# A change to a kernel

A Trainium2 kernel in Tile for eight cores. Each change is traced through the code before it is run; then its result is given, and at the end why.

## The inputs

From the reference program:

~~~python
D_MODEL = 1024
BATCH = 1
SEQ = 512
DEPTH = 1
D_MIX = D_MODEL
N_HEADS = 8
N_KV_HEADS = 2
HEAD_DIM = 64
D_ATTN = N_HEADS * HEAD_DIM
D_KV = N_KV_HEADS * HEAD_DIM
WINDOW = 128
BLOCK = 128
D_GMLP = D_MIX - D_ATTN
CHUNK = 128
N_GMLP_GROUPS = 8
GMLP_GROUP_DIM = D_GMLP // N_GMLP_GROUPS
D_IN = D_ATTN + 2 * D_KV + 2 * D_GMLP
N_EXPERTS = 16
CAPACITY_FACTOR = 2
D_FF_EXPERT = 2816
EPS = 1e-6
MASK_VALUE = -1e30
kernel_name = "hymba_ec_hybrid_encoder_block"
_drawn_inputs = setup_float32
def setup_float32(seed: int = 0) -> dict:
    key = jax.random.key(0)
    ks = jax.random.split(key, 24)
    nrm = jax.random.normal
    L, D = DEPTH, D_MODEL
    return {
        "x": nrm(ks[0], (BATCH, SEQ, D), jnp.float32),
        "c": nrm(ks[1], (BATCH, D), jnp.float32),
        "w_ada": nrm(ks[2], (L, D, 6 * D), jnp.float32) * (0.5 * D ** -0.5),
        "b_ada": 0.01 * nrm(ks[3], (L, 6 * D), jnp.float32),
        "norm_pre_mix": 1.0 + 0.1 * nrm(ks[4], (L, D), jnp.float32),
        "norm_post_mix": 1.0 + 0.1 * nrm(ks[5], (L, D), jnp.float32),
        "w_in": nrm(ks[6], (L, D, D_IN), jnp.float32) * D ** -0.5,
        "sink": 0.5 * nrm(ks[7], (L, N_HEADS), jnp.float32),
        "sgu_ln_g": 1.0 + 0.1 * nrm(ks[8], (L, D_GMLP), jnp.float32),
        "sgu_ln_b": 0.01 * nrm(ks[9], (L, D_GMLP), jnp.float32),
        "w_s": nrm(ks[10], (L, N_GMLP_GROUPS, CHUNK, CHUNK), jnp.float32) * CHUNK ** -0.5,
        "b_s": 1.0 + 0.1 * nrm(ks[11], (L, N_GMLP_GROUPS, CHUNK), jnp.float32),
        "norm_out_attn": 1.0 + 0.1 * nrm(ks[12], (L, D_ATTN), jnp.float32),
        "norm_out_gmlp": 1.0 + 0.1 * nrm(ks[13], (L, D_GMLP), jnp.float32),
        "w_out": nrm(ks[14], (L, D_MIX, D), jnp.float32) * D_MIX ** -0.5,
        "norm_pre_ffn": 1.0 + 0.1 * nrm(ks[15], (L, D), jnp.float32),
        "norm_post_ffn": 1.0 + 0.1 * nrm(ks[16], (L, D), jnp.float32),
        "w_router": nrm(ks[17], (L, D, N_EXPERTS), jnp.float32) * D ** -0.5,
        "w_gate": nrm(ks[18], (L, N_EXPERTS, D, D_FF_EXPERT), jnp.float32) * D ** -0.5,
        "w_up": nrm(ks[19], (L, N_EXPERTS, D, D_FF_EXPERT), jnp.float32) * D ** -0.5,
        "w_down": nrm(ks[20], (L, N_EXPERTS, D_FF_EXPERT, D), jnp.float32) * D_FF_EXPERT ** -0.5,
    }
def setup_float32(seed=0):
    import zlib
    import numpy as np
    out = dict(_drawn_inputs(seed))
    spreads = {}
    factors = {'sink': 6.305, 'sgu_ln_b': 17.039}
    for name, (base, spread) in spreads.items():
        noise = np.random.default_rng([zlib.crc32(name.encode()), seed]).standard_normal(out[name].shape)
        drawn = base * np.exp(spread * noise) if base else spread * noise
        out[name] = __import__('jax').numpy.asarray(drawn.astype(out[name].dtype))
    for name, factor in factors.items():
        out[name] = (out[name] * factor).astype(out[name].dtype)
    return out
def setup_inputs():
    return {k: jnp.asarray(v).astype(jnp.bfloat16) for k, v in setup_float32(0).items()}
~~~

## The kernel

This version passes the check below.

~~~python
import ml_dtypes
import numpy as np
import concourse.bass as bass
from concourse import mybir
from concourse.masks import make_identity
_A3 = ("core_a", "core_b", "hbm")
_GROUPS = [list(range(8))]
def input_shard_spec():
    return {
        "w_ada": (None, None, _A3),
        "b_ada": (None, _A3),
        "sink": (None, _A3),
        "sgu_ln_g": (None, _A3),
        "sgu_ln_b": (None, _A3),
        "w_s": (None, _A3, None, None),
        "b_s": (None, _A3, None),
        "norm_out_attn": (None, _A3),
        "norm_out_gmlp": (None, _A3),
        "w_gate": (None, _A3, None, None),
        "w_up": (None, _A3, None, None),
        "w_down": (None, _A3, None, None),
    }
def kernel(tc, ins, outs):
    nc = tc.nc
    bf, f32 = mybir.dt.bfloat16, mybir.dt.float32
    AF = mybir.ActivationFunctionType
    OP = mybir.AluOpType
    AX = mybir.AxisListType
    EPS = 1e-6
    PE, V, S, G = nc.tensor, nc.vector, nc.scalar, nc.gpsimd
    out = outs[0]
    tab_np = np.zeros((8, 3, 16, 2, 128), ml_dtypes.bfloat16)
    for r in range(8):
        for e in range(2):
            tab_np[r, :, 2 * r + e, e, :] = 1.0
    sel_tab = nc.inline_tensor(tab_np.reshape(8, 48, 2, 128), name="sel_tab")
    slope_tab = nc.inline_tensor(
        np.array([[-(2.0 ** -(r + 1))] for r in range(8)], np.float32), name="slope_tab"
    )
    def mm(o, l, r, start=True, stop=True):
        return PE.matmul(o, lhsT=l, rhs=r, start=start, stop=stop)
    def bc(ap, shape):
        return ap.to_broadcast(shape)
    def exchange(*sends):
        with tc.collective(replica_groups=_GROUPS, shared_outs=[d for d, _, _ in sends], sems=len(sends)) as cc:
            incs = [cc.remote_dma_broadcast_einops(d, s, remote_sem=sem, **p)
                    for sem, (d, s, p) in zip(cc.sems, sends)]
            for sem, inc, (d, _, _) in zip(cc.sems, incs, sends):
                cc.wait_inc(sem, inc, acquire=[d])
    BLK = 8192
    ET = mybir.EngineType
    with (
        tc.sbuf_pool(name="const", bufs=1) as cp,
        tc.sbuf_pool(name="big", bufs=1) as bp,
        tc.tile_pool(name="ps", bufs=1, space=bass.MemoryType.PSUM) as pp,
        tc.manual_schedule(engines={ET.PE, ET.Activation, ET.DVE}),
    ):
        uid = [0]
        def ps(tag, shape, dt=f32):
            uid[0] += 1
            return pp.tile(shape, dt, name=f"ps{tag}{uid[0]}", tag=f"ps{tag}", bufs=2)
        def sm(shape, dt=f32, name="t"):
            uid[0] += 1
            return cp.tile(shape, dt, name=f"{name}{uid[0]}")
        def at(off, shape, dt, name):
            uid[0] += 1
            return bp.tile(shape, dt, name=f"{name}{uid[0]}", offset=off)
        class Arena:
            def __init__(self, blk, nblk):
                self.off, self.end = blk * BLK, (blk + nblk) * BLK
            def __call__(self, shape, dt, name):
                n = int(np.prod(shape[1:])) * (2 if dt == bf else 4)
                n = (n + 31) // 32 * 32
                t = at(self.off, shape, dt, name)
                self.off += n
                assert self.off <= self.end, (name, self.off - self.end)
                return t
        early, mids = Arena(10, 7), Arena(17, 2)
        att, tok = Arena(19, 3), Arena(19, 3)
        LATE = 22 * BLK
        dum = sm([128, 1], f32, "dum")
        V.memset(dum[:], 0.0)
        dumo = sm([128, 1], f32, "dumo")
        def preload(func):
            S.activation(dumo[:], dum[:], func)
        identb = sm([128, 128], bf, "identb")
        make_identity(nc, identb[:])
        identf = sm([128, 128], f32, "identf")
        make_identity(nc, identf[:])
        onesb = sm([128, 128], bf, "onesb")
        G.memset(onesb[:], 1.0)
        negh = sm([128, 4], f32, "negh")
        G.memset(negh[:], -0.5)
        epst = sm([128, 1], f32, "epst")
        G.memset(epst[:], EPS)
        blk2 = sm([128, 2], bf, "blk2")
        G.memset(blk2[:], 0.0)
        G.memset(blk2[0:64, 0:1], 1.0)
        G.memset(blk2[64:128, 1:2], 1.0)
        tri = sm([128, 128], bf, "tri")
        G.affine_select(out=tri[:], in_=onesb[:], pattern=[[1, 128]], compare_op=OP.is_gt,
                        fill=0.0, base=0, channel_multiplier=-1)
        iot = sm([128, 64], f32, "iot")
        G.iota(iot[:], pattern=[[1, 64]], base=0, channel_multiplier=0,
               allow_small_or_imprecise_dtypes=True)
        dist = att([128, 384], f32, "dist")
        G.iota(dist[:], pattern=[[1, 384]], base=-128, channel_multiplier=-1,
               allow_small_or_imprecise_dtypes=True)
        pair = sm([128, 128], f32, "pair")
        G.tensor_tensor(out=pair[:, 0:64], in0=identf[:, 0:64], in1=identf[:, 64:128], op=OP.add)
        G.tensor_copy(pair[:, 64:128], pair[:, 0:64])
        def rstd_pool(dst, src, inv_n):
            V.tensor_scalar(out=dst, in0=src, scalar1=inv_n, scalar2=EPS, op0=OP.mult, op1=OP.add)
            G.tensor_tensor(out=dst, in0=dst, in1=negh[:, 0:dst.shape[-1]], op=OP.pow)
        def rstd_act(dst, src, inv_n):
            S.activation(dst, src, AF.Sqrt, bias=epst[:], scale=inv_n)
            V.reciprocal(dst, dst)
        queue = []
        WINDOW = 2.1
        def load(dst, src, us):
            d = nc.sync.dma_start(out=dst, in_=src)
            acc = 0.0
            for name, t in reversed(queue):
                if acc >= WINDOW:
                    tc.add_manual_dep(d.ins, name,
                                      mybir.DependencyInfo(mybir.DependencyClass.Sync, mybir.DependencyReason.DATA),
                                      reason="bound the DMA backlog")
                    break
                acc += t
            queue.append((d.ins.name, us))
        cpar = sm([8, 128], bf, "cpar")
        rows = lambda t, p=128: t[0].rearrange("(k p) -> k p", p=p)
        S.dma_start(out=cpar[:], in_=rows(ins["c"]))
        par1 = sm([14, 128], bf, "par1")
        S.dma_start(out=par1[0:6], in_=rows(ins["b_ada"]))
        S.dma_start(out=par1[6:14], in_=rows(ins["norm_pre_mix"]))
        par2 = sm([25, 128], bf, "par2")
        S.dma_start(out=par2[0:8], in_=rows(ins["norm_post_mix"]))
        S.dma_start(out=par2[8:16], in_=rows(ins["norm_pre_ffn"]))
        S.dma_start(out=par2[16:24], in_=rows(ins["norm_post_ffn"]))
        preload(AF.Silu)
        G.dma_start(out=par2[24:25, 0:64], in_=ins["norm_out_attn"][:, :])
        G.dma_start(out=par2[24:25, 64:128], in_=ins["norm_out_gmlp"][:, :])
        snkb = sm([128, 1], bf, "snkb")
        G.dma_start(out=snkb[:], in_=ins["sink"][0].partition_broadcast(128))
        bs = sm([1, 128], bf, "bs")
        G.dma_start(out=bs[:], in_=ins["b_s"][0])
        ws = sm([128, 128], bf, "ws")
        lng = sm([128, 64], bf, "lng")
        lnb = sm([128, 64], bf, "lnb")
        rtr = sm([128, 8, 16], bf, "rtr")
        wada = early([128, 8, 768], bf, "wada")
        wav = ins["w_ada"][0].rearrange("(k p) n -> p k n", p=128)
        for i in range(4):
            load(wada[:, 2 * i:2 * i + 2], wav[:, 2 * i:2 * i + 2], 1.2)
        x = early([128, 4, 1024], bf, "x")
        xv = ins["x"][0].rearrange("(a p) d -> p a d", p=128)
        for a in range(4):
            load(x[:, a], xv[:, a], 0.8)
        spid = nc.sync.partition_id()
        win = early([128, 8, 320], bf, "win")
        wiv = ins["w_in"][0].rearrange("(k p) n -> p k n", p=128)
        kvp = spid // 4
        for i, off in enumerate((spid * 64, kvp * 64 + 512, kvp * 64 + 640, spid * 64 + 768, spid * 64 + 1280)):
            load(win[:, :, 64 * i:64 * i + 64], wiv[:, :, bass.ds(off, 64)], 0.73)
        slope = sm([128, 1], f32, "slope")
        load(slope[:], slope_tab[bass.ds(spid, 1), :].squeeze(0).partition_broadcast(128), 0.05)
        CH = [(512 * i, 512) for i in range(5)] + [(2560, 256)]
        ring = [0]
        wt = {}
        def slot(shape, name):
            n = int(np.prod(shape[1:])) * 2
            if ring[0] + n > 22 * BLK:
                ring[0] = 0
            t = at(ring[0], shape, bf, name)
            ring[0] += n
            return t
        def stream():
            def down_piece(i, piece):
                c0, n = CH[i]
                nj, w = n // 128, 1024 if piece is None else 512
                for e in range(2):
                    t = slot([128, nj, w], f"wd{e}{i}{piece}")
                    wt["d", e, i, piece] = t
                    v = ins["w_down"][0, e, c0:c0 + n].rearrange("(p j) d -> p j d", j=nj)
                    if piece is None:
                        for j in range(nj):
                            load(t[:, j], v[:, j], 0.79)
                            yield
                    else:
                        tv = t[:].rearrange("p j (h c) -> p j h c", h=2)
                        v = v.rearrange("p j (h q c) -> q p j h c", h=2, q=2)[piece]
                        for j in range(0, nj, 2):
                            load(tv[:, j:j + 2], v[:, j:j + 2], 0.79)
                            yield
            for i in range(7):
                if i < 6:
                    c0, n = CH[i]
                    for m, w in (("g", ins["w_gate"]), ("u", ins["w_up"])):
                        for e in range(2):
                            t = slot([128, 8, n], f"w{m}{e}{i}")
                            v = w[0, e].rearrange("(k p) f -> p k f", p=128)
                            wt[m, e, i] = t
                            for k in range(0, 8, 2):
                                load(t[:, k:k + 2], v[:, k:k + 2, c0:c0 + n], 0.79 * n / 512)
                                yield
                if i:
                    yield from down_piece(i - 1, None if i < 4 else 0)
            for i in (3, 4, 5):
                yield from down_piece(i, 1)
        stream_it = stream()
        def feed(n):
            for _ in range(n):
                next(stream_it, None)
        feed(3)
        load(ws[:], ins["w_s"][0, 0], 0.1)
        feed(3)
        load(lng[:], ins["sgu_ln_g"][0].partition_broadcast(128), 0.1)
        feed(3)
        load(lnb[:], ins["sgu_ln_b"][0].partition_broadcast(128), 0.1)
        feed(22)
        load(rtr[:], ins["w_router"][0].rearrange("(k p) n -> p k n", p=128), 0.1)
        feed(3)
        sel = sm([48, 2, 128], bf, "sel")
        load(sel[:], sel_tab[bass.ds(spid, 1)].rearrange("o a b c -> (o a) b c"), 0.05)
        feed(3)
        xrow = sm([128, 512], bf, "xrow")
        for h in range(2):
            load(xrow[64 * h:64 * h + 64], ins["x"][0, bass.ds(spid * 64, 64), 512 * h:512 * h + 512], 0.2)
            feed(1 + h)
        wout = at(LATE, [128, 8, 1024], bf, "wout")
        for i in range(2):
            v = ins["w_out"][0, 512 * i:512 * i + 512].rearrange("(r p) n -> p r n", p=64)
            for r in range(0, 8, 2):
                load(wout[64 * i:64 * i + 64, r:r + 2], v[:, r:r + 2], 0.8)
        msk = att([128, 384], f32, "msk")
        absd = att([128, 384], f32, "absd")
        V.scalar_tensor_tensor(out=absd[:], in0=dist[:], scalar=-1.0, in1=dist[:], op0=OP.mult, op1=OP.max)
        V.tensor_scalar(out=msk[:], in0=absd[:], scalar1=128.0, scalar2=-1e30, op0=OP.is_gt, op1=OP.mult)
        pt = ps("C", [128, 8], bf)
        PE.transpose(pt[:], cpar[:], identb[0:8, 0:8])
        sil = sm([128, 8], f32, "sil")
        S.activation(sil[:], pt[:], AF.Silu)
        chl = sm([128, 8, 2], bf, "chl")
        V.tensor_copy(chl[:, :, 0], sil[:])
        V.tensor_tensor(out=chl[:, :, 1], in0=sil[:], in1=chl[:, :, 0], op=OP.subtract)
        pt = ps("C", [128, 14], bf)
        PE.transpose(pt[:], par1[:], identb[0:14, 0:14])
        par1T = sm([128, 14], f32, "par1T")
        V.tensor_copy(par1T[:], pt[:])
        bada, npre = par1T[:, 0:6], par1T[:, 6:14]
        pm = ps("A", [128, 6, 2])
        for j in range(6):
            for k in range(8):
                mm(pm[:, j, :], wada[:, k, 128 * j:128 * j + 128], chl[:, k, :], k == 0, k == 7)
        mo = sm([128, 6], f32, "mo")
        V.tensor_tensor(out=mo[:], in0=pm[:, :, 0], in1=bada, op=OP.add)
        V.tensor_tensor(out=mo[:], in0=pm[:, :, 1], in1=mo[:], op=OP.add)
        modT = sm([128, 8, 6], f32, "modT")
        exchange((modT[:], mo[:], dict(repeat="R p f -> S p R f")))
        mod = modT[:].rearrange("p r f -> p (r f)")
        shift1, scale1, gate1, shift2, scale2, gate2 = (mod[:, 8 * i:8 * i + 8] for i in range(6))
        xT = early([128, 8, 512], bf, "xT")
        ssq = sm([128, 4], f32, "ssq")
        junk = early([128, 1024], bf, "junk")
        A1 = sm([128, 8], f32, "A1")
        sh = sm([128, 8], bf, "sh")
        for a in range(4):
            pt = ps("C", [128, 8, 128], bf)
            for k in range(8):
                PE.transpose(pt[:, k, :], x[:, a, 128 * k:128 * k + 128], identb[:])
            V.tensor_copy(xT[:, :, 128 * a:128 * a + 128], pt[:])
            if a < 3:
                S.activation(junk[:], x[:, a, :], AF.Square, accum_out=ssq[:, a:a + 1])
        V.scalar_tensor_tensor(out=A1[:], in0=scale1, scalar=1.0, in1=npre, op0=OP.add, op1=OP.mult)
        V.tensor_copy(sh[:], shift1)
        whi = early([128, 8, 320], bf, "whi")
        wlo = early([128, 8, 320], bf, "wlo")
        shb = early([128, 8, 128], bf, "shb")
        G.tensor_copy(shb[:], bc(sh[:].unsqueeze(2), [128, 8, 128]))
        pj = [ps("AB"[a % 2], [128, 320]) for a in range(4)]
        pb = ps("C", [128, 320])
        def proj(k, a):
            mm(pj[a][:], xT[:, k, 128 * a:128 * a + 128], whi[:, k, :], k == 0, False)
            mm(pj[a][:], xT[:, k, 128 * a:128 * a + 128], wlo[:, k, :], False, k == 7)
        for k in range(8):
            S.activation(whi[:, k, :], win[:, k, :], AF.Copy, scale=A1[:, k:k + 1])
            V.scalar_tensor_tensor(out=wlo[:, k, :], in0=win[:, k, :], scalar=A1[:, k:k + 1], in1=whi[:, k, :],
                                   op0=OP.mult, op1=OP.subtract)
            if k < 6:
                for a in range(4):
                    proj(k, a)
            if k == 1:
                for i in range(8):
                    mm(pb[:], shb[:, i, :], win[:, i, :], i == 0, i == 7)
        S.activation(junk[:], x[:, 3, :], AF.Square, accum_out=ssq[:, 3:4])
        bias = early([128, 320], f32, "bias")
        S.activation(bias[:], pb[:], AF.Copy)
        preload(AF.Gelu_apprx_tanh)
        V.scalar_tensor_tensor(out=msk[:], in0=absd[:], scalar=slope[:], in1=msk[:], op0=OP.mult, op1=OP.add)
        r1 = sm([128, 4], f32, "r1")
        rstd_pool(r1[:], ssq[:], 1.0 / 1024)
        for a in range(4):
            for k in (6, 7):
                proj(k, a)
        pt = ps("C", [128, 128], bf)
        PE.transpose(pt[:], ws[:], identb[:])
        wsT = sm([128, 128], bf, "wsT")
        V.tensor_copy(wsT[:], pt[:])
        pt = ps("C", [128, 25], bf)
        PE.transpose(pt[:], par2[:], identb[0:25, 0:25])
        par2T = sm([128, 25], f32, "par2T")
        V.tensor_copy(par2T[:], pt[:])
        npost, npref, npostf, gwo = (par2T[:, a:b] for a, b in ((0, 8), (8, 16), (16, 24), (24, 25)))
        mc = sm([128, 4, 8], f32, "mc")
        G.tensor_tensor(out=mc[:, 0], in0=gate1, in1=npost, op=OP.mult)
        G.tensor_scalar(out=mc[:, 1], in0=scale2, scalar1=1.0, scalar2=None, op0=OP.add)
        G.tensor_tensor(out=mc[:, 1], in0=mc[:, 1], in1=npref, op=OP.mult)
        G.tensor_copy(mc[:, 2], shift2)
        G.tensor_tensor(out=mc[:, 3], in0=gate2, in1=npostf, op=OP.mult)
        mhl = sm([128, 4, 2, 8], bf, "mhl")
        G.tensor_copy(mhl[:, :, 0], mc[:])
        G.tensor_tensor(out=mhl[:, :, 1], in0=mc[:], in1=mhl[:, :, 0], op=OP.subtract)
        qkv = mids([128, 4, 192], bf, "qkv")
        zg = mids([128, 4, 128], f32, "zg")
        gel = mids([128, 4, 128], f32, "gel")
        st = sm([128, 8], f32, "st")
        sqj = sm([128, 64], f32, "sqj")
        ptq = ps("C", [128, 512], bf)
        ptk = ps("C", [128, 512], bf)
        for a in range(4):
            V.scalar_tensor_tensor(out=zg[:, a, :], in0=pj[a][:, 192:320], scalar=r1[:, a:a + 1],
                                   in1=bias[:, 192:320], op0=OP.mult, op1=OP.add)
            V.scalar_tensor_tensor(out=qkv[:, a, :], in0=pj[a][:, 0:192], scalar=r1[:, a:a + 1],
                                   in1=bias[:, 0:192], op0=OP.mult, op1=OP.add)
            S.activation(gel[:, a, 64:128], zg[:, a, 64:128], AF.Gelu_apprx_tanh, accum_out=st[:, a:a + 1])
            PE.transpose(ptq[0:64, 128 * a:128 * a + 128], qkv[:, a, 0:64], identb[:])
            PE.transpose(ptk[0:64, 128 * a:128 * a + 128], qkv[:, a, 64:128], identb[:])
        for a in range(4):
            S.activation(gel[:, a, 0:64], zg[:, a, 0:64], AF.Gelu_apprx_tanh)
            V.scalar_tensor_tensor(out=sqj[:], in0=gel[:, a, 64:128], scalar=1.0, in1=gel[:, a, 64:128],
                                   op0=OP.mult, op1=OP.mult, accum_out=st[:, 4 + a:5 + a])
        feed(28)
        sta = sm([128, 8, 8], f32, "sta")
        exchange((sta[:], st[:], dict(repeat="R p f -> S p R f")))
        snk = sm([128, 1], f32, "snk")
        G.tensor_copy(snk[:], snkb[:])
        qT = att([64, 512], bf, "qT")
        kT = att([64, 512], bf, "kT")
        S.activation(qT[:], ptq[0:64, :], AF.Copy)
        V.tensor_copy(kT[:], ptk[0:64, :])
        preload(AF.Exp)
        po = ps("O", [128, 512])
        span = [(max(0, b - 1), min(4, b + 2)) for b in range(4)]
        width = [(k1 - k0) * 128 for k0, k1 in span]
        pq, sc, pr = [], [], []
        mx, nm, es, den = (sm([128, 4], f32, n) for n in ("mx", "nm", "es", "den"))
        for b, (k0, k1) in enumerate(span):
            pq.append(ps("AB"[b % 2], [128, 384]))
            mm(pq[b][:, :width[b]], qT[:, 128 * b:128 * b + 128], kT[:, 128 * k0:128 * k1])
            sc.append(att([128, 384], f32, "sc"))
            pr.append(att([128, 384], bf, "pr"))
        for b, (k0, k1) in enumerate(span):
            n, j0 = width[b], (k0 - b + 1) * 128
            V.scalar_tensor_tensor(out=sc[b][:, :n], in0=pq[b][:, :n], scalar=0.125, in1=msk[:, j0:j0 + n],
                                   op0=OP.mult, op1=OP.add)
            V.tensor_reduce(out=mx[:, b:b + 1], in_=sc[b][:, :n], axis=AX.X, op=OP.max)
            if b % 2:
                two = slice(b - 1, b + 1)
                V.tensor_scalar(out=nm[:, two], in0=mx[:, two], scalar1=snk[:], scalar2=-1.0, op0=OP.max, op1=OP.mult)
                for q in (b - 1, b):
                    S.activation(sc[q][:, :width[q]], sc[q][:, :width[q]], AF.Exp, bias=nm[:, q:q + 1],
                                 accum_out=den[:, q:q + 1])
                S.activation(es[:, two], nm[:, two], AF.Exp, bias=snk[:])
        pu = ps("C", [128, 512])
        for a in range(4):
            PE.transpose(pu[64:128, 128 * a:128 * a + 128], gel[:, a, 0:64], identf[:])
        uT = mids([128, 512], f32, "uT")
        S.activation(uT[64:128, :], pu[64:128, :], AF.Copy)
        ls = sm([128, 8], f32, "ls")
        lv = sm([128, 4], f32, "lv")
        def norm_p(b0):
            two = slice(b0, b0 + 2)
            V.tensor_tensor(out=den[:, two], in0=den[:, two], in1=es[:, two], op=OP.add)
            V.reciprocal(den[:, two], den[:, two])
            for q in (b0, b0 + 1):
                V.tensor_scalar(out=pr[q][:, :width[q]], in0=sc[q][:, :width[q]], scalar1=den[:, q:q + 1],
                                scalar2=None, op0=OP.mult)
        norm_p(0)
        V.tensor_reduce(out=ls[:], in_=sta[:].rearrange("p r f -> p f r"), axis=AX.X, op=OP.add)
        V.tensor_scalar(out=ls[:], in0=ls[:], scalar1=1.0 / 512, scalar2=None, op0=OP.mult)
        V.tensor_tensor(out=lv[:], in0=ls[:, 0:4], in1=ls[:, 0:4], op=OP.mult)
        V.tensor_tensor(out=lv[:], in0=ls[:, 4:8], in1=lv[:], op=OP.subtract)
        V.tensor_scalar(out=lv[:], in0=lv[:], scalar1=0.0, scalar2=EPS, op0=OP.max, op1=OP.add)
        G.tensor_tensor(out=lv[:], in0=lv[:], in1=negh[:], op=OP.pow)
        norm_p(2)
        vc = mids([128, 4, 64], f32, "vc")
        vn = mids([128, 4, 64], bf, "vn")
        for a in range(4):
            V.scalar_tensor_tensor(out=vc[:, a, :], in0=gel[:, a, 64:128], scalar=ls[:, a:a + 1], in1=lng[:],
                                   op0=OP.subtract, op1=OP.mult)
        for a in range(4):
            V.scalar_tensor_tensor(out=vn[:, a, :], in0=vc[:, a, :], scalar=lv[:, a:a + 1], in1=lnb[:],
                                   op0=OP.mult, op1=OP.add)
        prT = [att([128, 384], bf, "prT") for _ in range(2)]
        snd = mids([128, 8, 132], bf, "snd")
        sqT = mids([128, 512], bf, "sqT")
        pz = ps("B", [128, 512])
        def prob_t(b):
            pt = ps("C", [128, 384], bf)
            for j in range(width[b] // 128):
                PE.transpose(pt[:, 128 * j:128 * j + 128], pr[b][:, 128 * j:128 * j + 128], identb[:])
            S.activation(prT[b % 2][:, :width[b]], pt[:, :width[b]], AF.Copy)
        def pv(b):
            k0, k1 = span[b]
            for j in range(k1 - k0):
                mm(po[0:64, 128 * b:128 * b + 128], qkv[:, k0 + j, 128:192],
                   prT[b % 2][:, 128 * j:128 * j + 128], j == 0, j == k1 - k0 - 1)
        prob_t(0)
        prob_t(1)
        pv(0)
        prob_t(2)
        pv(1)
        prob_t(3)
        pv(2)
        pv(3)
        preload(AF.Sqrt)
        for a in range(4):
            mm(pz[64:128, 128 * a:128 * a + 128], vn[:, a, :], wsT[:], True, False)
            mm(pz[64:128, 128 * a:128 * a + 128], onesb[0:1, 0:64], bs[:], False, True)
        G.memset(snd[64:128, :, 128:132], 0.0)
        ch = lambda t, a, b: t[a:b].rearrange("p (s t) -> p s t", s=8)
        pov = po[0:64, :].rearrange("p (s t) -> p s t", s=8)
        S.activation(snd[0:64, :, 0:64], pov, AF.Copy, scale=gwo[0:64])
        S.activation(sqT[0:64], po[0:64, :], AF.Square)
        V.tensor_tensor(out=uT[64:128, :], in0=pz[64:128, :], in1=uT[64:128, :], op=OP.mult)
        V.scalar_tensor_tensor(out=snd[0:64, :, 64:128], in0=pov, scalar=gwo[0:64], in1=snd[0:64, :, 0:64],
                               op0=OP.mult, op1=OP.subtract)
        S.activation(sqT[64:128], uT[64:128, :], AF.Square)
        S.activation(snd[64:128, :, 0:64], ch(uT, 64, 128), AF.Copy, scale=gwo[64:128])
        V.scalar_tensor_tensor(out=snd[64:128, :, 64:128], in0=ch(uT, 64, 128), scalar=gwo[64:128],
                               in1=snd[64:128, :, 0:64], op0=OP.mult, op1=OP.subtract)
        pst = ps("C", [64, 8, 2])
        for s in range(8):
            mm(pst[:, s, :], sqT[:, 64 * s:64 * s + 64], blk2[:])
        V.tensor_copy(snd[0:64, :, 128:130], pst[:])
        V.tensor_tensor(out=snd[0:64, :, 130:132], in0=pst[:], in1=snd[0:64, :, 128:130], op=OP.subtract)
        att2 = Arena(19, 3)
        att2.off = att.off
        hbs = [att2([128, 16, 64], bf, "hb") for _ in range(3)]
        rcv = tok([128, 8, 132], bf, "rcv")
        exchange((rcv[:], snd[:], dict(rearrange="R p S w -> S p R w")))
        feed(8)
        def spread(i, hb):
            G.tensor_copy(hb[:], bc(mhl[:, i].rearrange("p a k -> p (a k)").unsqueeze(2), [128, 16, 64]))
        def row(hb, r, eng):
            p = ps("A", [128, 512])
            for k in range(8):
                h, c = k // 4, 128 * (k % 4)
                for i in range(2):
                    mm(p[64 * h:64 * h + 64, c:c + 128], hb[:, 8 * i + k, :], identb[:], i == 0, i == 1)
            if eng is S:
                S.activation(r[:], p[:], AF.Copy)
            else:
                V.tensor_copy(r[:], p[:])
            return r
        g1r, a2r, s2r = (tok([128, 512], f32, n) for n in ("g1r", "a2r", "s2r"))
        for i, (r, eng) in enumerate(((g1r, S), (a2r, V), (s2r, S))):
            spread(i, hbs[i])
            row(hbs[i], r, eng)
        o1 = tok([128, 512], f32, "o1")
        sq = tok([128, 512], f32, "sq")
        tst = sm([128, 4], f32, "tst")
        S.activation(sq[:], xrow[:], AF.Square, accum_out=tst[:, 3:4])
        rs = sm([64, 2], f32, "rs")
        V.tensor_reduce(out=rs[:], in_=rcv[0:64, :, 128:132].rearrange("p r (i f) -> p f r i", i=2),
                        axis=AX.XY, op=OP.add)
        pn = ps("C", [128, 2])
        mm(pn[:], pair[0:64, :], rs[:])
        rag = sm([128, 2], f32, "rag")
        rstd_act(rag[:], pn[:], 1.0 / 512)
        pw = [ps("O", [128, 512]) for _ in range(2)]
        for r in range(8):
            for i in range(2):
                for s in range(2):
                    for h in range(2):
                        q = slice(64 * s, 64 * s + 64)
                        mm(pw[s][64 * h:64 * h + 64, :], rcv[q, r, 64 * i:64 * i + 64],
                           wout[q, r, 512 * h:512 * h + 512], r == 0 and i == 0, r == 7 and i == 1)
        S.activation(o1[:], pw[0][:], AF.Copy, scale=rag[:, 0:1])
        V.scalar_tensor_tensor(out=o1[:], in0=pw[1][:], scalar=rag[:, 1:2], in1=o1[:], op0=OP.mult, op1=OP.add)
        ag = tok([128, 512], f32, "ag")
        x1 = sm([128, 512], f32, "x1")
        S.activation(sq[:], o1[:], AF.Square, accum_out=tst[:, 0:1])
        V.tensor_tensor(out=ag[:], in0=o1[:], in1=g1r[:], op=OP.mult)
        S.activation(sq[:], ag[:], AF.Square, accum_out=tst[:, 1:2])
        V.scalar_tensor_tensor(out=x1[:], in0=ag[:], scalar=2.0, in1=xrow[:], op0=OP.mult, op1=OP.mult,
                               accum_out=tst[:, 2:3])
        pn = ps("C", [128, 4])
        mm(pn[:], pair[:], tst[:])
        rr = sm([128, 4], f32, "rr")
        pc = sm([128, 4], f32, "pc")
        S.activation(rr[:, 0:1], pn[:, 0:1], AF.Sqrt, bias=epst[:], scale=1.0 / 1024)
        V.tensor_copy(pc[:], pn[:])
        V.reciprocal(rr[:, 0:1], rr[:, 0:1])
        V.scalar_tensor_tensor(out=rr[:, 2:3], in0=pc[:, 1:2], scalar=rr[:, 0:1], in1=pc[:, 2:3], op0=OP.mult, op1=OP.add)
        V.scalar_tensor_tensor(out=rr[:, 2:3], in0=rr[:, 2:3], scalar=rr[:, 0:1], in1=pc[:, 3:4], op0=OP.mult, op1=OP.add)
        S.activation(rr[:, 1:2], rr[:, 2:3], AF.Sqrt, bias=epst[:], scale=1.0 / 1024)
        V.scalar_tensor_tensor(out=x1[:], in0=ag[:], scalar=rr[:, 0:1], in1=xrow[:], op0=OP.mult, op1=OP.add)
        V.reciprocal(rr[:, 1:2], rr[:, 1:2])
        preload(AF.Exp)
        h2h = tok([128, 512], bf, "h2h")
        h2l = tok([128, 512], bf, "h2l")
        hT = tok([128, 2, 512], bf, "hT")
        hp = [ps("C", [128, 512], bf) for _ in range(2)]
        hs = [slice(0, 256), slice(256, 512)]
        for w in hs:
            V.scalar_tensor_tensor(out=o1[:, w], in0=x1[:, w], scalar=rr[:, 1:2], in1=a2r[:, w],
                                   op0=OP.mult, op1=OP.mult)
            V.tensor_tensor(out=o1[:, w], in0=o1[:, w], in1=s2r[:, w], op=OP.add)
            S.activation(h2h[:, w], o1[:, w], AF.Copy)
        for w in hs:
            V.tensor_tensor(out=h2l[:, w], in0=o1[:, w], in1=h2h[:, w], op=OP.subtract)
        for i, t in enumerate((h2h, h2l)):
            for c in range(4):
                PE.transpose(hp[i][:, 128 * c:128 * c + 128], t[:, 128 * c:128 * c + 128], identb[:])
        S.activation(hT[:, 0], hp[0][:], AF.Copy)
        V.tensor_copy(hT[:, 1], hp[1][:])
        pl = ps("A", [64, 16])
        for i in range(2):
            for k in range(8):
                o = 128 * (k % 4) + 64 * (k // 4)
                mm(pl[:], hT[:, i, o:o + 64], rtr[:, k, :], i == 0 and k == 0, i == 1 and k == 7)
        lm = sm([64, 4], f32, "lm")
        V.tensor_reduce(out=lm[:, 0:1], in_=pl[:], axis=AX.X, op=OP.max)
        V.tensor_scalar(out=lm[:, 1:2], in0=lm[:, 0:1], scalar1=-1.0, scalar2=None, op0=OP.mult)
        aff = sm([64, 16], f32, "aff")
        S.activation(aff[:], pl[:], AF.Exp, bias=lm[:, 1:2], accum_out=lm[:, 2:3])
        V.reciprocal(lm[:, 3:4], lm[:, 2:3])
        V.tensor_scalar(out=aff[:], in0=aff[:], scalar1=lm[:, 3:4], scalar2=None, op0=OP.mult)
        a3 = sm([64, 3, 16], bf, "a3")
        V.tensor_copy(a3[:, 0], aff[:])
        V.tensor_tensor(out=aff[:], in0=aff[:], in1=a3[:, 0], op=OP.subtract)
        V.tensor_copy(a3[:, 1], aff[:])
        V.tensor_tensor(out=a3[:, 2], in0=aff[:], in1=a3[:, 1], op=OP.subtract)
        pa = ps("A", [48, 64], bf)
        PE.transpose(pa[:], a3[:].rearrange("t i e -> t (i e)"), identb[0:64, 0:64])
        affT = sm([48, 64], bf, "affT")
        V.tensor_copy(affT[:], pa[:])
        affA = tok([48, 8, 64], bf, "affA")
        h2a = at(LATE, [128, 8, 512], bf, "h2a")
        exchange((h2a[:], h2h[:], dict(repeat="R p f -> S p R f")),
                 (affA[:], affT[:], dict(repeat="R p f -> S p R f")))
        hb3 = tok([128, 16, 64], bf, "hb3")
        spread(3, hb3)
        g2r = row(hb3, at(LATE + 14336, [128, 512], f32, "g2r"), S)
        aflat = affA[:].rearrange("e r t -> e (r t)")
        pcol = ps("C", [128, 4, 2])
        for a in range(4):
            mm(pcol[:, a, :], aflat[:, 128 * a:128 * a + 128], sel[:, :, 0])
        acol = sm([128, 4, 2], f32, "acol")
        V.tensor_copy(acol[:], pcol[:])
        ncol = sm([128, 4], f32, "ncol")
        V.tensor_scalar(out=ncol[:], in0=acol[:, :, 1], scalar1=-1.0, scalar2=None, op0=OP.mult)
        cnt = sm([128, 4, 2], f32, "cnt")
        pr_ = [ps("A", [128, 512]) for _ in range(2)]
        cj = at(LATE + 8192, [128, 512], bf, "cj")
        cj2 = at(LATE + 9216, [128, 512], bf, "cj2")
        for e in (1, 0):
            mm(pr_[e][:], sel[:, e, :], aflat)
        for a in range(4):
            V.tensor_scalar(out=cj[:], in0=pr_[0][:], scalar1=acol[:, a, 0:1], scalar2=0.0,
                            op0=OP.is_gt, op1=OP.add, accum_out=cnt[:, a, 0:1])
            S.activation(cj2[:], pr_[1][:], AF.Sign, bias=ncol[:, a:a + 1], accum_out=cnt[:, a, 1:2])
        V.tensor_scalar(out=cnt[:, :, 1], in0=cnt[:, :, 1], scalar1=511.0, scalar2=0.5, op0=OP.add, op1=OP.mult)
        mskb = sm([128, 4, 2], bf, "mskb")
        V.tensor_scalar(out=mskb[:], in0=cnt[:], scalar1=64.0, scalar2=None, op0=OP.is_lt)
        ppos = ps("C", [128, 4, 2])
        for a in range(4):
            for b in range(a):
                mm(ppos[:, a, :], onesb[:], mskb[:, b, :], b == 0, False)
            mm(ppos[:, a, :], tri[:], mskb[:, a, :], a == 0, True)
        pos = sm([128, 4, 2], f32, "pos")
        V.scalar_tensor_tensor(out=pos[:], in0=ppos[:], scalar=1.0, in1=mskb[:], op0=OP.add, op1=OP.mult)
        V.tensor_scalar(out=pos[:], in0=pos[:], scalar1=-1.0, scalar2=None, op0=OP.add)
        P = at(LATE + 10240, [128, 4, 128], bf, "P")
        V.tensor_tensor(out=P[:].rearrange("p a (e j) -> p (a e) j", e=2),
                        in0=bc(iot[:].unsqueeze(1), [128, 8, 64]),
                        in1=bc(pos[:].rearrange("p a e -> p (a e)").unsqueeze(2), [128, 8, 64]), op=OP.is_equal)
        Px = at(LATE + 11264, [128, 4, 128], bf, "Px")
        V.tensor_copy(Px[0:64], P[64:128])
        S.activation(Px[64:128], P[0:64], AF.Copy)
        px = [ps("B", [128, 4, 128]) for _ in range(2)]
        for c in range(4):
            for r in range(8):
                for h in range(2):
                    q = slice(64 * h, 64 * h + 64)
                    mm(px[h][:, c, :], h2a[q, r, 128 * c:128 * c + 128],
                       (P if r % 2 == h else Px)[q, r // 2, :], r == 0, r == 7)
        xsT = sm([128, 8, 128], bf, "xsT")
        V.tensor_copy(xsT[:, 0:4], px[0][:])
        S.activation(xsT[:, 4:8], px[1][:], AF.Copy)
        preload(AF.Silu)
        PT = sm([128, 512], bf, "PT")
        gate = sm([128, 1], f32, "gate")
        def gates():
            pt = ps("C", [128, 512], bf)
            for a in range(4):
                PE.transpose(pt[:, 128 * a:128 * a + 128], P[:, a, :], identb[:])
            V.tensor_copy(PT[:], pt[:])
            ahl = sm([128, 4, 4], bf, "ahl")
            V.tensor_copy(ahl[:, :, 0:2], acol[:])
            V.tensor_tensor(out=ahl[:, :, 2:4], in0=acol[:], in1=ahl[:, :, 0:2], op=OP.subtract)
            pgt = ps("C", [128, 4])
            for a in range(4):
                mm(pgt[:], P[:, a, :], ahl[:, a, :], a == 0, a == 3)
            gt4 = sm([128, 4], f32, "gt4")
            V.tensor_copy(gt4[:], pgt[:])
            for e in range(2):
                h = slice(64 * e, 64 * e + 64)
                V.tensor_tensor(out=gate[h], in0=gt4[h, e:e + 1], in1=gt4[h, 2 + e:3 + e], op=OP.add)
        feed(1000)
        pout = [ps("O", [128, 512]) for _ in range(2)]
        hid = {}
        def up(i):
            n = CH[i][1]
            pg_, pu_ = ps("A", [128, 512]), ps("B", [128, 512])
            for m, acc in (("g", pg_), ("u", pu_)):
                for k in range(8):
                    for e in range(2):
                        mm(acc[64 * e:64 * e + 64, :n], xsT[:, k, 64 * e:64 * e + 64],
                           wt[m, e, i][:, k, :], k == 0, k == 7)
                if i == 0 and m == "g":
                    gates()
            sg = at(LATE + 2048 + 2048 * (i % 2), [128, 512], f32, "sg")
            S.activation(sg[:, :n], pg_[:, :n], AF.Silu)
            hid[i] = at(LATE + 1024 * (i % 2), [128, 512], bf, "hid")
            V.scalar_tensor_tensor(out=hid[i][:, :n], in0=pu_[:, :n], scalar=gate[:], in1=sg[:, :n],
                                   op0=OP.mult, op1=OP.mult)
        hidT = {}
        def turn(i):
            nj = CH[i][1] // 128
            hv = hid[i][:, :CH[i][1]].rearrange("q (p j) -> q j p", j=nj)
            pt = ps("C", [128, 4, 128], bf)
            for j in range(nj):
                PE.transpose(pt[:, j, :], hv[:, j, :], identb[:])
            hidT[i] = at(LATE + 6144 + 1024 * (i if i > 2 else i % 2), [128, 4, 128], bf, "hidT")
            V.tensor_copy(hidT[i][:, :nj], pt[:, :nj, :])
        def down(i, p):
            nj = CH[i][1] // 128
            for j in range(nj):
                for e in range(2):
                    if i < 3:
                        w = wt["d", e, i, None][:, j, :].rearrange("p (h q c) -> p q h c", h=2, q=2)[:, p]
                    else:
                        w = wt["d", e, i, p][:, j, :].rearrange("p (h c) -> p h c", h=2)
                    mm(pout[p][64 * e:64 * e + 64, :].rearrange("p (h c) -> p h c", h=2),
                       hidT[i][:, j, 64 * e:64 * e + 64], w, i == 0 and j == 0, i == 5 and j == nj - 1)
        for i in range(6):
            up(i)
            if i:
                turn(i - 1)
                down(i - 1, 0)
                if i < 4:
                    down(i - 1, 1)
        turn(5)
        down(5, 0)
        preload(AF.Sqrt)
        END = 17 * BLK
        osb = [at(LATE + 12288 + 1024 * p, [128, 512], bf, f"osb{p}") for p in range(2)]
        yb = at(14 * BLK, [128, 8, 256], bf, "yb")
        ya = at(18 * BLK, [128, 8, 256], bf, "ya")
        yb1 = [at(14 * BLK + 4096 + 2048 * q, [128, 8, 128], bf, f"yb1{q}") for q in range(2)]
        ya1 = [at(15 * BLK + 2048 * q, [128, 8, 128], bf, f"ya1{q}") for q in range(2)]
        fa = [at(16 * BLK + 4096 * p, [128, 8, 256], bf, f"fa{p}") for p in range(2)]
        def scatter(p, c0, n, dst):
            g = 512 // n
            for b, s in enumerate(range(0, 8, g)):
                py = ps("ABC"[(c0 // 128 + b) % 3], [128, g, n])
                for i in range(g):
                    for h in range(2):
                        mm(py[64 * h:64 * h + 64, i, :], PT[:, 64 * (s + i):64 * (s + i) + 64],
                           osb[p][:, 256 * h + c0:256 * h + c0 + n])
                if b % 2:
                    V.tensor_copy(dst[:, s:s + g], py[:])
                else:
                    S.activation(dst[:, s:s + g], py[:], AF.Copy)
        S.activation(osb[0][:], pout[0][:], AF.Copy)
        down(3, 1)
        scatter(0, 0, 256, yb)
        exchange((ya[:], yb[:], dict(rearrange="R p S f -> S p R f")))
        down(4, 1)
        down(5, 1)
        V.tensor_copy(osb[1][:], pout[1][:])
        for q in range(2):
            scatter(1, 128 * q, 128, yb1[q])
        exchange(*((ya1[q][:], yb1[q][:], dict(rearrange="R p S f -> S p R f")) for q in range(2)))
        yq = at(END + 1024, [128, 256], f32, "yq")
        yg = [at(END + 2048 + 1024 * p, [128, 256], f32, f"yg{p}") for p in range(2)]
        fin = [at(END + 4096 + 512 * p, [128, 256], bf, f"fin{p}") for p in range(2)]
        ys = sm([128, 4], f32, "ys")
        pn = ps("C", [128, 1])
        parts = [(ya, 0, 256), (ya1[0], 256, 128), (ya1[1], 384, 128)]
        for q, (src, c0, n) in enumerate(parts):
            w = slice(c0 % 256, c0 % 256 + n)
            py = ps("AB"[q % 2], [128, n])
            for r in range(8):
                mm(py[:], identb[:], src[:, r, :], r == 0, r == 7)
            if q:
                mm(pn[:], pair[:], ys[:, q - 1:q], q == 1, False)
            S.activation(yq[:, 0:n], py[:], AF.Square, accum_out=ys[:, q:q + 1])
            V.tensor_tensor(out=yg[c0 // 256][:, w], in0=py[:], in1=g2r[:, c0:c0 + n], op=OP.mult)
        mm(pn[:], pair[:], ys[:, 2:3], False, True)
        rstd_act(ys[:, 3:4], pn[:], 1.0 / 1024)
        for p in range(2):
            V.scalar_tensor_tensor(out=fin[p][:], in0=yg[p][:], scalar=ys[:, 3:4],
                                   in1=x1[:, 256 * p:256 * p + 256], op0=OP.mult, op1=OP.add)
        exchange(*((fa[p][:], fin[p][:], dict(repeat="R p f -> S p R f")) for p in range(2)))
        ov = out[0].rearrange("(r t) (h q c) -> q h t r c", t=64, h=2, q=2)
        for p in range(2):
            nc.sync.dma_start(out=ov[p, 0], in_=fa[p][0:64])
            S.dma_start(out=ov[p, 1], in_=fa[p][64:128])
~~~

## The check

Each version is built for the chip and then run in the instruction-level simulator with its race detector on. The run must end, and the outputs must be finite and agree with the reference within bounds. A version can fail by a data race, a semaphore race, a deadlock, NaN or inf, wrong values, a read of memory that it has not written, or a refusal by the build. The simulator fills memory that was never written with NaN and refuses most reads of bytes that still belong to an earlier tile. Tile gives a tile its slot at its first write; tiles of one tag take their slots in the order in which the code first writes them, while other ready work may be reordered; a deadlock over slots is found when the kernel is built. The race detector takes semaphore waits and drains, with what follows from them, as order. Queue order serves between TensorE's matmuls and transposes, except in the row-tile case below; on another engine it does not order a compute instruction's write after an earlier compute instruction's read, whatever the distance. It also counts as data races, when nothing orders them, two engines on one PSUM bank and 32-partition quadrant, reads included; two matmuls from different row tiles of one tiling mode into one bank and quadrant; and two Pool instructions in which different Q7 cores both read or both write the same 16 partitions, the cores being counted from each operand's start partition. A wait on an engine's compute instruction covers its earlier compute instructions. Most reads of SBUF or PSUM bytes last written under another tensor's name are refused, padding included.

## Change 1, to the kernel above

~~~diff
--- before.py
+++ after.py
@@ -673,15 +673,16 @@
         yb1 = [at(14 * BLK + 4096 + 2048 * q, [128, 8, 128], bf, f"yb1{q}") for q in range(2)]
         ya1 = [at(15 * BLK + 2048 * q, [128, 8, 128], bf, f"ya1{q}") for q in range(2)]
         fa = [at(16 * BLK + 4096 * p, [128, 8, 256], bf, f"fa{p}") for p in range(2)]
+        fcut = ((0, 0, 128), (0, 128, 256), (1, 0, 256))
         def scatter(p, c0, n, dst):
             g = 512 // n
             for b, s in enumerate(range(0, 8, g)):
-                py = ps("ABC"[(c0 // 128 + b) % 3], [128, g, n])
+                py = ps("ABC"[(c0 // 128 + b) % 3], [128, g, n], bf)
                 for i in range(g):
                     for h in range(2):
                         mm(py[64 * h:64 * h + 64, i, :], PT[:, 64 * (s + i):64 * (s + i) + 64],
                            osb[p][:, 256 * h + c0:256 * h + c0 + n])
-                if b % 2:
+                if b % 2 == 0:
                     V.tensor_copy(dst[:, s:s + g], py[:])
                 else:
                     S.activation(dst[:, s:s + g], py[:], AF.Copy)
@@ -691,7 +692,7 @@
         exchange((ya[:], yb[:], dict(rearrange="R p S f -> S p R f")))
         down(4, 1)
         down(5, 1)
-        V.tensor_copy(osb[1][:], pout[1][:])
+        S.activation(osb[1][:], pout[1][:], AF.Copy)
         for q in range(2):
             scatter(1, 128 * q, 128, yb1[q])
         exchange(*((ya1[q][:], yb1[q][:], dict(rearrange="R p S f -> S p R f")) for q in range(2)))
@@ -712,10 +713,10 @@
             V.tensor_tensor(out=yg[c0 // 256][:, w], in0=py[:], in1=g2r[:, c0:c0 + n], op=OP.mult)
         mm(pn[:], pair[:], ys[:, 2:3], False, True)
         rstd_act(ys[:, 3:4], pn[:], 1.0 / 1024)
-        for p in range(2):
-            V.scalar_tensor_tensor(out=fin[p][:], in0=yg[p][:], scalar=ys[:, 3:4],
-                                   in1=x1[:, 256 * p:256 * p + 256], op0=OP.mult, op1=OP.add)
-        exchange(*((fa[p][:], fin[p][:], dict(repeat="R p f -> S p R f")) for p in range(2)))
+        for p, a, b in fcut:
+            V.scalar_tensor_tensor(out=fin[p][:, a:b], in0=yg[p][:, a:b], scalar=ys[:, 3:4],
+                                   in1=x1[:, 256 * p + a:256 * p + b], op0=OP.mult, op1=OP.add)
+        exchange(*((fa[p][:, :, a:b], fin[p][:, a:b], dict(repeat="R p f -> S p R f")) for p, a, b in fcut))
         ov = out[0].rearrange("(r t) (h q c) -> q h t r c", t=64, h=2, q=2)
         for p in range(2):
             nc.sync.dma_start(out=ov[p, 0], in_=fa[p][0:64])
~~~

### Trace

1. The diff, in order.
 - `fcut = ((0, 0, 128), (0, 128, 256), (1, 0, 256))`: a plain tuple of (half, from, to).
 - In `scatter`, `py` becomes bf16 (`[128, g, n], bf`). Tags psA, psB and psC keep their order.
 - In `scatter`, the evacuation test becomes `b % 2 == 0`, so even b goes to VectorE and odd b to ScalarE.
 - `osb[1]` is written by `S.activation(..., AF.Copy)` instead of `V.tensor_copy`, reading `pout[1]`.
 - The `fin` loop runs over three column ranges, writing `fin[p][:, a:b]` from `yg` and `x1`.
 - The last exchange sends three pieces into slices of `fa`, with three semaphores instead of two.

2. `fcut`. The name is read only in the final loop and the final generator, both after its definition and in the same function. It touches no memory, so this closes.

3. `py` in bf16: shapes first. For `scatter(0, 0, 256, yb)`, g = 2, s = 0, 2, 4, 6 and b = 0..3, with `py` `[128, 2, 256]`. The tags are "ABC"[b % 3] = A, B, C, A. For `scatter(1, 0, 128, yb1[0])`, g = 4, s = 0, 4, and the tags are A, B. For `scatter(1, 128, 128, yb1[1])`, c0 // 128 = 1, so they are B, C. Each tile shrinks from 2048 to 1024 bytes per partition, and PSUM tiles are padded to one bank. Bank count and slot rotation are unchanged.

4. `py` in bf16: who writes it? The writer is `mm(py[64 * h:64 * h + 64, i, :], PT[:, 64 * (s + i):64 * (s + i) + 64], osb[p][...])`. `mm` is `PE.matmul(o, lhsT=l, rhs=r, start=start, stop=stop)`, an ordinary matmul with start and stop both True and no transpose argument. Is a 2-byte PSUM output legal for it? The Trainium skill, PSUM page, gives TensorE's write as by matmul, fp32 out on TRN2, except transposes, which write the input dtype uncast. It allows non-transpose matmuls to write bf16 only on another generation. Other bf16 PSUM tiles in the kernel settle the contrast: `ptq`, `ptk`, `hp`, `pa`, `pt` in `prob_t`, `turn` and `gates`, and the `x` blocks are all written by `PE.transpose`. Every tile that `mm` writes, such as `pj`, `pq`, `pz`, `pw`, `pl`, `px`, `pout` and the old `py`, has the default f32.

5. Could the matmul be taken as a transpose? `PT` is the one-hot dispatch matrix after `gates()`, cut to 64 columns, and `osb` is the moving data. It acts as a row selection, but nothing turns transpose mode on. The output is therefore a real fp32 sum over 128 rows, which would have to be narrowed on the way into PSUM. The operand is outside the stated rule for trn2 on the first trip, `scatter(0, 0, 256, yb)`, b = 0, i = 0, h = 0. No runtime condition guards it, so this holds on every schedule.

6. What would the values be if such an output were accepted? Each output element is a sum over the slots of both experts, at most two nonzero terms per token on this core. `yb` is bf16 anyway, so the old path rounded fp32 to bf16 at the evacuation. Rounding at the PSUM write gives the same precision. If accepted, the numbers would stay within bounds, and no accumulation spans several matmuls. The danger is legality, not accuracy.

7. The parity swap. For n = 256, b = 0 and 2 go to VectorE, and b = 1 and 3 to ScalarE. For n = 128, b = 0 goes to VectorE and b = 1 to ScalarE. Both engines may read PSUM in any dtype at element alignment, and the writes to `dst` are in SBUF. Does each region get one evacuation? `dst[:, s:s + g]` covers 0..7 once. Tile tracks the dependency from the matmuls to either engine, so the swap closes.

8. `osb[1]` on ScalarE. `pout[1]` is complete after `down(5, 1)`, whose last matmul has i == 5 and j == nj - 1. The output is bf16 in SBUF at LATE + 13312. The input is f32 PSUM, legal for ScalarE. `osb[0]` is already evacuated by the same form, and the reading matmuls depend on the new writer. `preload(AF.Sqrt)` precedes it, and Copy is filler in every table set according to the Trainium skill, ScalarE page, so no wrong table is read.

9. The `fin` loop. Trip 1: p = 0, columns 0:128, `x1[:, 0:128]`. Trip 2: p = 0, 128:256, `x1[:, 128:256]`. Trip 3: p = 1, 0:256, `x1[:, 256:512]`. Together they write every byte of `fin[0]` and `fin[1]` once. Sources: `yg[0]` comes whole from q = 0, and `yg[1]` in two 128-column parts from q = 1 and 2. `ys[:, 3:4]` is ready from `rstd_act`. All of it was written before the reads.

10. The three sends. `fa[p][:, :, a:b]` is `[128, 8, b-a]` and `fin[p][:, a:b]` is `[128, b-a]`, so `R p f -> S p R f` with repeat fits: 8 pieces of 128, 128 and 256 columns. `sems=len(sends)` gives three, each zipped to one send and one `wait_inc` with its own `inc`. Can two increments meet one wait? Not those of two of the three sends: each send has its own semaphore. Two sends land in `fa[0]`, on disjoint columns. The final `nc.sync` and `S` reads of `fa[0]` follow the acquires of both slices. The handling of two `shared_outs` in one tile lies inside the collective helper, which is not printed, so the verdict does not rest on it.

11. Weighing. Steps 7 to 10 close on the printed lines. Step 4 leaves an ordinary matmul with a bf16 PSUM output, outside the trn2 rule, met while the kernel is being built and before any race or value can appear. The remaining doubt is whether the builder enforces that rule; if it does not, step 6 indicates harmless values. The forecast is a refusal at the first `mm` in `scatter`.

Verdict before the run: the build refuses it (chance of passing: 17 in 100).

### Result

The version was refused by the build.

~~~text
AssertionError: matmul output must be fp32 out.dtype=bfloat16
~~~

## Trying a fix

Step 4 found this fault. The message's `out.dtype=bfloat16` is the dtype of `py`, which the change allocates with `bf` in `scatter` and which `mm` fills by an ordinary matmul. The repair has to give `py` its default f32 again; everything else in the change can stay.

~~~diff
--- before.py
+++ after.py
@@ -678,5 +678,5 @@
             g = 512 // n
             for b, s in enumerate(range(0, 8, g)):
-                py = ps("ABC"[(c0 // 128 + b) % 3], [128, g, n], bf)
+                py = ps("ABC"[(c0 // 128 + b) % 3], [128, g, n])
                 for i in range(g):
                     for h in range(2):
~~~

With `py` in f32, g * n = 512 columns fill one bank of 2048 bytes, as before the change, and the narrowing to bf16 happens at the evacuation. The swapped parity, `osb[1]` on ScalarE and the three `fin` ranges keep their dependencies. The new risk is the last exchange, hidden so far: three semaphores, and two sends into column slices of `fa[0]`, which the collective may refuse as shared outputs or as strided destinations. Chance of passing: 72 in 100.

The patched version was refused by the build.

~~~text
(Matmult: I-610)Source Kernel "test_kernel:timed_kernel"File "kernel.py",line 377 [INTERNAL_ERROR] [NCC_IBIR151] PSUM partition on transpose matrix multiplication outputs must be 0, got partition 64 instead! - Please open a support ticket at https:/issues/new. You may also be able to obtain more information using the 'XLA_IR_DEBUG' and 'XLA_HLO_DEBUG' environment variables.
~~~

### A second try, on top of the first

The fp32 complaint is gone, so the first cause was right; a later stage of the build now shows a second refusal. Line 377, counted in the printed code, is `PE.transpose(pu[64:128, 128 * a:128 * a + 128], gel[:, a, 0:64], identf[:])`: a transpose whose output starts at PSUM partition 64, where the message demands 0. No line of the change touches it, and the print does not show why the kernel before the change passed. The other transposes start at partition 0: `ptq` and `ptk` use `[0:64]`, the rest whole tiles. The u half must still reach partitions 64 to 127, because `uT` and `pz` use them. Exchanging the halves of `gel` and transposing all 128 columns puts u there with the output starting at 0. A plain fp32 `mm` to `pu[64:128]` would also avoid transpose mode, but no fp32 matmul printed writes at partition 64.

~~~diff
--- before.py
+++ after.py
@@ -334,10 +334,10 @@
             V.scalar_tensor_tensor(out=qkv[:, a, :], in0=pj[a][:, 0:192], scalar=r1[:, a:a + 1],
                                    in1=bias[:, 0:192], op0=OP.mult, op1=OP.add)
-            S.activation(gel[:, a, 64:128], zg[:, a, 64:128], AF.Gelu_apprx_tanh, accum_out=st[:, a:a + 1])
+            S.activation(gel[:, a, 0:64], zg[:, a, 64:128], AF.Gelu_apprx_tanh, accum_out=st[:, a:a + 1])
             PE.transpose(ptq[0:64, 128 * a:128 * a + 128], qkv[:, a, 0:64], identb[:])
             PE.transpose(ptk[0:64, 128 * a:128 * a + 128], qkv[:, a, 64:128], identb[:])
         for a in range(4):
-            S.activation(gel[:, a, 0:64], zg[:, a, 0:64], AF.Gelu_apprx_tanh)
-            V.scalar_tensor_tensor(out=sqj[:], in0=gel[:, a, 64:128], scalar=1.0, in1=gel[:, a, 64:128],
+            S.activation(gel[:, a, 64:128], zg[:, a, 0:64], AF.Gelu_apprx_tanh)
+            V.scalar_tensor_tensor(out=sqj[:], in0=gel[:, a, 0:64], scalar=1.0, in1=gel[:, a, 0:64],
                                    op0=OP.mult, op1=OP.mult, accum_out=st[:, 4 + a:5 + a])
         feed(28)
@@ -375,5 +375,5 @@
         pu = ps("C", [128, 512])
         for a in range(4):
-            PE.transpose(pu[64:128, 128 * a:128 * a + 128], gel[:, a, 0:64], identf[:])
+            PE.transpose(pu[:, 128 * a:128 * a + 128], gel[:, a, :], identf[:])
         uT = mids([128, 512], f32, "uT")
         S.activation(uT[64:128, :], pu[64:128, :], AF.Copy)
@@ -398,5 +398,5 @@
         vn = mids([128, 4, 64], bf, "vn")
         for a in range(4):
-            V.scalar_tensor_tensor(out=vc[:, a, :], in0=gel[:, a, 64:128], scalar=ls[:, a:a + 1], in1=lng[:],
+            V.scalar_tensor_tensor(out=vc[:, a, :], in0=gel[:, a, 0:64], scalar=ls[:, a:a + 1], in1=lng[:],
                                    op0=OP.subtract, op1=OP.mult)
         for a in range(4):
~~~

All readers and writers of `gel` move together: v with its two sums and `vc` use columns 0 to 63, u uses 64 to 127. `pu` stays one bank, 4 times 128 fp32 columns, and `uT` reads the same partitions and values. Rows 0 to 63 of `pu` are written and never read. The remaining risk is a further refusal that this one hid, or the two sends into column slices of `fa[0]`. Chance of passing: 77 in 100.

The patched version passed the check.

The run confirms that the patched version passes; it was not run on a chip. The f32 `py` cures the fault; it takes back the bf16 type of `py` and keeps the rest of the change. That the `gel` exchange was needed is not proven: the kernel above passes with the transpose at `pu[64:128]`.

## Why change 1 failed

The deciding rule is the builder's assertion, and the Trainium skill's PSUM page agrees: TensorE writes fp32 on trn2, except transposes, which write the input dtype. Before the change, `ps` gave `py` its default `dt=f32`, and the rounding to bf16 took place at the copy into `dst`.

The second refusal states a rule of its own: the output of a transpose matmul must start at PSUM partition 0. No line of the change touches the `pu` transpose, and the kernel above has the same one and passes, so what brought this refusal about is not shown. The printed runs do not explain why the build refused that line once. They show only that the version with the halves of `gel` exchanged, where no transpose starts at partition 64, is accepted.

On a chip. The build refuses this version, so no program exists and nothing reaches a chip.

The trace in hindsight. The forecast was right, and by the real cause. Step 4 decided it, and step 5 confirmed that nothing turns transpose mode on. The tags and sizes in step 3 recount correctly.

The first result settles the doubt left in step 11, whether the builder enforces the rule. Step 6, on the values if such an output were accepted, was not run. Step 10 left the two slices of `fa[0]` in `shared_outs` to a helper that is not printed; the patched version keeps those sends and passes.

The trace had no reason to examine the `pu` transpose, which the change leaves alone. The refusal there after the first try shows that the removal of one fault does not promise a pass.

To carry over. When a change gives a PSUM tile a 2-byte type, find the TensorE instruction that writes it: on trn2 a transpose may write its 2-byte input type there, but an ordinary matmul must write fp32.
